# A change to a kernel

A Trainium2 kernel in raw Bass. Each change is traced through the code before it is run; then its result is given, and at the end why.

## The inputs

From the reference program:

~~~python
D_MODEL = 1024
BATCH = 1
SEQ = 256
DEPTH = 2
N_A_LAYERS = DEPTH // 2
N_B_LAYERS = DEPTH - N_A_LAYERS
POOL_WINDOWS = (2, 4, 8, 16)
N_POOL_GROUPS = len(POOL_WINDOWS)
POOL_GROUP = D_MODEL // N_POOL_GROUPS
HEAD_DIM = 64
N_HEADS = D_MODEL // HEAD_DIM
MOBA_BLOCK = 256
MOBA_TOPK = 3
Q_BLOCK = 128
NUM_BUCKETS = 32
MAX_DISTANCE = 128
D_FF = -(-8 * D_MODEL // (3 * 256)) * 256
EPS = 1e-6
N_MIXERS = 4
N_HEADS_GROUP = D_MODEL // (N_MIXERS * HEAD_DIM)
GROUP_WIDTH = N_HEADS_GROUP * HEAD_DIM
MIX_WIDTH = N_MIXERS * GROUP_WIDTH
Q_BLK = 128
GRID_W = 64
NA_ROWS = 8
NA_COLS = 16
DIFF_QK_DIM = HEAD_DIM // 2
DIL_PATTERNS = ((128, 1), (512, 4), (2048, 16))
MLA_Q_RANK = D_MODEL // 4
MLA_KV_RANK = D_MODEL // 8
MLA_NOPE = HEAD_DIM
MLA_ROPE = HEAD_DIM // 2
MLA_V = HEAD_DIM
ROPE_THETA = 10000.0
T5_BUCKETS = 32
T5_MAX_DIST = 1024
T5_HEADS = 2 * N_HEADS_GROUP
D_FF_2 = ((8 * D_MODEL + 3 * 256 - 1) // (3 * 256)) * 256
_drawn_inputs = setup_inputs
def setup_inputs(seed=0):
    out = dict(first_inputs(seed))
    for name, value in second_inputs(seed + 1).items():
        if name != "x":
            out[name + "_2"] = value
    return out
def setup_inputs(seed=0):
    import zlib
    import numpy as np
    out = dict(_drawn_inputs(seed))
    spreads = {}
    factors = {'kv_norm': 2.668, 'na_rpb_2': 4.45, 'mla_q_norm_2': 8.0, 'mla_kv_norm_2': 6.864}
    for name, (base, spread) in spreads.items():
        noise = np.random.default_rng([zlib.crc32(name.encode()), seed]).standard_normal(out[name].shape)
        drawn = base * np.exp(spread * noise) if base else spread * noise
        out[name] = __import__('jax').numpy.asarray(drawn.astype(out[name].dtype))
    for name, factor in factors.items():
        out[name] = (out[name] * factor).astype(out[name].dtype)
    return out
~~~

## The kernel

This version passes the check below. Parts that the changes do not touch are left out, as marked.

~~~python
import math
from contextlib import ExitStack
import numpy as np
import concourse.bass as bass
from concourse import mybir
F32 = mybir.dt.float32
F32R = mybir.dt.float32r
ALU = mybir.AluOpType
ACT = mybir.ActivationFunctionType
AX_X = mybir.AxisListType.X
P = 128
T = 256
D = 1024
TT = T // P
KC = D // P
HALF = 512
DFF = 2816
FB = 256
# ... lines 19 to 26 left out
HD = 64
NBUCKET = 32
SEQ_D = 2 * T
MLA_QR, MLA_KVR, ROPE = 256, 128, 32
# ... lines 31 to 96 left out
def moba_script():
    def unit(n):
        return [("unit", n), ("split", n + 2), ("proj", n)]
# ... lines 100 to 102 left out
    def S(*x):
        return [("S", i) for i in x] + [("N", i) for i in x]
    def TH(*x):
        return [("T", i) for i in x]
    def V(g):
        return [("V", 4 * g + h) for h in range(4)] + [("O", g)]
    s += S(0, 1) + unit(6) + TH(0, 1) + S(2, 3) + unit(7) + TH(2, 3) + V(0)
    s += S(4, 5) + unit(8) + TH(4, 5) + S(6, 7) + [("tile", 9, 0), ("split", 11)] + TH(6, 7) + V(1)
    s += S(8, 9) + [("tile", 9, 1), ("proj", 10)] + TH(8, 9) + S(10, 11) + [("unit", 11), ("split", 12), ("proj", 11)] + TH(10, 11) + V(2)
    s += S(12, 13) + [("unit", 12), ("split", 13), ("split", 14)] + TH(12, 13) + S(14, 15) + unit(13) + TH(14, 15) + V(3)
    s += unit(14) + [("unit", 15)]
    return s
def mix_script():
    s = []
    def unit(n):
        return [("unit", n), ("split", n + 2), ("proj", n)]
    def S(*x):
        return [("S", i) for i in x]
    def N(*x):
        return [("N", i) for i in x]
    def TH(*x):
        return [("T", i) for i in x]
    def V(*x):
        return [("V", i) for i in x]
    s += [("latent",), ("split", 2), ("latent_out",), ("split", 3)]
    s += unit(2) + [("near_low", 2), ("mla_T",)] + unit(3) + [("near_low", 3), ("mla_G",)] + unit(4)
    s += S(0, 1) + [("diff_low", 4)] + N(0, 1) + unit(5)
    s += TH(0, 1) + S(2, 3) + [("diff_low", 5)] + N(2, 3) + unit(6)
# ... lines 131 to 139 stand in the diff
    ctx = ExitStack()
    with ctx:
        def sb(name, shape, dt=F32):
            return ctx.enter_context(nc.sbuf_tensor(name, shape, dt))
        def sem(name):
            return ctx.enter_context(nc.semaphore(name))
# ... lines 146 to 149 left out
        xn = sb("xn", [P, TT, D])
# ... lines 151 to 153 left out
        o_hi = sb("o_hi", [P, KC + 2, T], F32R)
        o_lo = sb("o_lo", [P, KC + 2, T], F32R)
# ... lines 156 to 158 left out
        vg = sb("vg", [P, 2, TT, 4 * HD])
        bias = sb("bias", [P, 5120])
        pr = sb("pr", [P, 8, 2, T])
        pt = sb("pt", [P, 4, 2 * T])
        ident = sb("ident", [P, P])
        junk = sb("junk", [P, HALF], mybir.dt.bfloat16)
# ... lines 165 to 187 left out
        subln_s = sb("subln_s", [P, 2])
        mlag = sb("mlag", [P, 2, 3])
        wuq = sb("wuq", [P, 2, 4, P])
        wukv = sb("wukv", [P, 4, 2, HD])
# ... lines 192 to 194 left out
        gain_rows = xn[0:KC, 0, 0:P]
# ... lines 196 to 200 left out
        diff_lo = {4: xn[:, 1, 0:HALF].rearrange("p (c n) -> p c n", c=2), 5: xn[:, 1, HALF:D].rearrange("p (c n) -> p c n", c=2)}
# ... lines 202 to 208 left out
        gate32 = pr[:, 4, :, :]
        up32 = pr[:, 5, :, :]
        def lat(t):
            return xn[:, 0, t * LAT_W:(t + 1) * LAT_W]
# ... lines 213 to 218 stand in the diff
        bias_dil = bias[:, 1536:3072].rearrange("p (h k) -> p h k", h=4)
        bias_na = bias[:, 3072:5120].rearrange("p (q h k) -> p q h k", q=2, h=4)
        banks = ctx.enter_context(nc.psum_tensor("bank", [P, 8, HALF], F32))
        bank = [banks[:, i, :] for i in range(8)]
# ... lines 223 to 225 left out
        raw_in = [sem(f"raw_in{i}") for i in range(SLOTS)]
        hi_ready, lo_ready, units_used = sem("hi_ready"), sem("lo_ready"), sem("units_used")
        x_in = [sem("x_in0"), sem("x_in1")]
        small_in, scale_in, ident_in = sem("small_in"), sem("scale_in"), sem("ident_in")
        pool_w_in, pool_hi, pool_lo, pool_out = sem("pool_w_in"), sem("pool_hi"), sem("pool_lo"), sem("pool_out")
        gain_turned, gcol_ready, last_square = sem("gain_turned"), sem("gcol_ready"), sem("last_square")
        table_in, onehot_in = sem("table_in"), sem("onehot_in")
        layer_in = [sem("layer_in0"), sem("layer_in1")]
        gains_in = [sem("gains_in0"), sem("gains_in1")]
        band_in = sem("band_in")
        scratch_out, bias_in, bias2_in, na_in = sem("scratch_out"), sem("bias_in"), sem("bias2_in"), sem("na_in")
        na_ready = sem("na_ready")
        diff_low, diff_in = sem("diff_low"), [sem("diff_in%d" % k) for k in range(4)]
        near_low, near_in = sem("near_low"), sem("near_in")
        consts_set, pad_set, vec_done, vec_out = sem("consts_set"), sem("pad_set"), sem("vec_done"), sem("vec_out")
        x_ready, squares, msq_ready, rstd_ready = sem("x_ready"), sem("squares"), sem("msq_ready"), sem("rstd_ready")
        xn_ready, xT_ready, hT_hi, hT_lo = sem("xn_ready"), sem("xT_ready"), sem("hT_hi"), sem("hT_lo")
        acc_ready = sem("acc_ready")
        scaled_ready = sem("scaled_ready")
        gate_sum, up_sum = sem("gate_sum"), sem("up_sum")
        silu_ready, glu_ready, act_hi, act_ready = sem("silu_ready"), sem("glu_ready"), sem("act_hi"), sem("act_ready")
        act_tile0 = sem("act_tile0")
        gate_up_tile0, act_transposed = sem("gate_up_tile0"), sem("act_transposed")
        proj_out, pair_tile0 = sem("proj_out"), sem("pair_tile0")
        key_half, keys_out = sem("key_half"), sem("keys_out")
        scores, maxed, exped, summed, normed = sem("scores"), sem("maxed"), sem("exped"), sem("summed"), sem("normed")
        transposed, pt_ready, pv_done = sem("transposed"), sem("pt_ready"), sem("pv_done")
        out_hi, out_lo = sem("out_hi"), sem("out_lo")
        mla_sq, mla_ms, mla_rs, mla_lat, mla_t, mla_tT = (sem("mla_sq"), sem("mla_ms"), sem("mla_rs"),
                                                          sem("mla_lat"), sem("mla_t"), sem("mla_tT"))
# ... lines 256 to 261 stand in the diff
        NORM_X = {0: 0, 1: 1, 2: 2, 3: 2, 4: 3, 5: 4, 6: 5, 7: 6, 8: 7, 9: 8, 10: 9}
        XN_NO = {0: 0, 1: 1, 2: 2, 3: 3, 4: 4, 6: 5, 7: 6, 8: 7, 9: 8}
        HT_NO = {0: 0, 1: 1, 2: 2, 3: 3, 4: 4, 6: 5, 7: 6, 8: 7, 9: 8}
        ACC_NO = {1: 0, 2: 1, 3: 2, 4: 3, 6: 4, 7: 5, 8: 6, 9: 7}
        GAIN_SRC = {0: a["norm_mixer"][0], 1: a["norm_ffn"][0], 2: a["kv_norm"], 3: a["norm_mixer"][1],
# ... lines 267 to 269 left out
                  7: FFN_U[2] + 32, 8: MIX_U[1] + 14, 9: FFN_U[3] + 32}
        AFTER_FFN = (2, 4, 7, 9)
        def tile_no(v, t):
            return 8 + 2 * t + (v - 4) if v in (4, 5) else 2 * v + t
        def part_no(v, t, h):
# ... lines 275 to 283 stand in the diff
        T_BEFORE = {}
        freed = {i: i + 1 for i in range(16)}
        for l in range(2):
            i0, q0, _ = stage_items(l)
            nt = 0
            for ev in mix_script():
                if ev[0] == "T":
# ... lines 291 to 297 stand in the diff
        def down_from(tile, start, n):
            ap = tile[:, 0:n]
            return bass.AP(ap.tensor, ap.offset + start, [list(ap.ap[0]), [-1, n]])
        def mix_bank(n):
            return (6 if n in (2, 3) else 4) + n % 2
# ... lines 303 to 306 left out
        def pair_cols(n):
            low, high = slice(0, FB), slice(FB, 2 * FB)
            return (low, high) if slot_of(n) < slot_of(n + 1) else (high, low)
        def pair_of(w, n, kc):
            a_, b_ = sorted((slot_of(n), slot_of(n + 1)))
            return w[:, a_:b_ + 1:b_ - a_, kc * FB:(kc + 1) * FB]
        def k8(w, c0, width=FB):
# ... lines 314 to 342 left out
        def _(sp):
            def load(src, n, b=0, slot=None):
                if not (isinstance(n, int) and n < SLOTS and isinstance(b, int)):
                    sp.wait_ge(lo_ready, n - 2 + 3 * b)
# ... lines 347 to 388 left out
            sp.dma_start(pt[:, 0:2, :].rearrange("p a b -> p (a b)"), a["pool_scale"].broadcast_to([P, D])).then_inc(scale_in, 16)
# ... lines 390 to 465 left out
            for t in range(TT):
                for h in range(2):
                    sp.wait_ge(fin, 2 * t + h + 1)
                    sp.dma_start(ov[t][:, h * HALF:(h + 1) * HALF], xn[:, t, h * HALF:(h + 1) * HALF]).then_inc(stored, 16)
            sp.wait_ge(stored, 64)
        @block.gpsimd
        def _(pool):
# ... lines 473 to 475 left out
            pool.dma_start(ident[:, :], c["c_ident"]).then_inc(ident_in, 16)
# ... lines 477 to 493 left out
            def load_near(l, n):
# ... lines 495 to 497 left out
                for to, slot, parts in stacks:
                    for b, part in enumerate(parts):
                        for r in range(2):
                            pool.dma_start(to[HD * b:HD * b + HD, slot + r:slot + r + 3:2, :],
                                           part[HD * r:HD * r + HD].bitcast(F32R)).then_inc(near_in, 16)
# ... lines 503 to 509 left out
            def mix(l):
# ... lines 511 to 519 left out
                pool.wait_ge(scores, 16 + 20 * l + 6)
                load_diff(5, (10, 11), diff_in[1])
                pool.wait_ge(scores, 16 + 20 * l + 8)
# ... lines 523 to 542 left out
        def _(act):
            def split(n, b=0):
# ... lines 545 to 549 left out
                act.activation(whi[:, s, 0:w], raw[:, s, 0:w], ACT.Copy).then_inc(hi_ready, 1)
# ... lines 551 to 560 left out
            def h_out(j, t, h):
                dst = o_hi if j == 3 else h_hi
                act.wait_ge(xT_ready, 4 * (HT_NO[j] - 1) + 2 * t + h + 1)
                act.activation(dst[:, 4 * h:4 * h + 4, t * P:(t + 1) * P],
                               bank[2 * t + h][:, :].rearrange("p (c k) -> p c k", c=4), ACT.Copy).then_inc(hT_hi, 1)
# ... lines 566 to 579 left out
            def ffn(f):
                u0, e0, g0 = FFN_U[f], NB * f, (NB - 1) * f
                norm([1, 4, 7, 9][f], late_split=u0 + 1, by_tile=True)
                if f == 0:
                    act.wait_ge(vec_done, 1)
                    act.activation(vecs[0:24, :], bank[6][0:24, :], ACT.Copy).then_inc(vec_out, 1)
# ... lines 586 to 600 left out
                def first_act_hi():
                    act.wait_ge(act_transposed, f + 1)
                    act.activation(o_hi[:, 0:2, :], bank[ACC[2]][:, :].rearrange("p (c k) -> p c k", c=2), ACT.Copy).then_inc(act_hi, 1)
# ... lines 604 to 629 left out
            def proj_copy(no, n, dst, bk, scale=1.0):
                act.wait_ge(units_used, n + 1)
                act.activation(dst, bk, ACT.Copy, scale=scale).then_inc(proj_out, 1)
            def exps(i, item, biased, width0=T):
                act.wait_ge(maxed, i + 1)
                s = i % 8
                for q in range(2):
                    w = width0 if q == 0 else T
                    src = pr[:, s, q, 0:w] if biased else bank[i % 2][:, q * T:q * T + w]
                    e = act.activation(pr[:, s, q, 0:w], src, ACT.Exp, bias=negmax[:, s, q:q + 1],
                                       scale=-1.0 if biased else 1.0, accum_out=psumrow[:, s, q:q + 1])
                e.then_inc(exped, 1)
            def pt_copy(q, head, width):
                act.wait_ge(transposed, q + 1)
                if head >= 4:
                    act.wait_ge(pv_done, head - 3)
                act.activation(pt[:, head % 4, 0:width], bank[2 + q % 2][:, 0:width], ACT.Copy).then_inc(pt_ready, 1)
            def o_copy(no, nheads, bk, chunk):
                act.wait_ge(pv_done, nheads)
                act.activation(o_hi[:, chunk:chunk + 2, :], bank[bk][:, :].rearrange("p (c k) -> p c k", c=2),
                               ACT.Copy).then_inc(out_hi, 1)
            act.wait_ge(zeros_set, 1)
            act.activation(junk[:, 0:T], o_lo[:, 0, :].bitcast(F32), ACT.Square).then_inc(warmed, 1)
# ... lines 653 to 656 left out
            act.activation(gcol[:, :], bank[7][:, 0:KC], ACT.Copy).then_inc(gcol_ready, 1)
            def pool_whi(part):
                act.wait_ge((pool_w_in, raw_in[0])[part], 16)
                cols = slice(part * UNIT // 2, (part + 1) * UNIT // 2)
                act.activation(whi[:, 0, cols], raw[:, 0, cols], ACT.Copy).then_inc((pool_hi, hi_ready)[part], 1)
# ... lines 662 to 671 left out
            for ev in moba_script():
# ... lines 673 to 679 left out
                elif k == "proj" and ev[1] < 12:
                    n = ev[1]
                    bk = bank[6 if n == 2 else 4 + n % 2]
                    if n in MOBA_V:
                        if n == 10:
                            act.wait_ge(pv_done, 8)
# ... lines 686 to 690 left out
                        i.then_inc(proj_out, 2)
# ... lines 692 to 702 left out
            def mix(l):
                i0, q0, p0 = stage_items(l)
                hd0 = 16 + 16 * l
                u0 = MIX_U[l]
                if l == 0:
                    done = [16]
                    def next_square(src, t, h, acc):
                        act.wait_ge(squares, done[0])
                        act.activation(junk[:, :], src[:, t, h * HALF:(h + 1) * HALF], ACT.Square, scale=1.0 / 32,
# ... lines 712 to 718 left out
                    def square_scaled(t, h):
                        act.wait_ge(scaled_ready, 2 * t + h + 1)
                        next_square(xn, t, h, usq)
# ... lines 722 to 731 left out
                    for h in range(2):
                        h_out(6, 1, h)
                else:
                    norm(8, late_split=u0 + 1)
# ... lines 736 to 742 stand in the diff
                        bk = bank[mix_bank(n)]
                        if n < 11:
                            g, kind = MIX_PROJ[n]
                            par = (g + 1) % 2
                            dst = (kg, qg, vg)[kind][:, par].rearrange("p a b -> p (a b)")
# ... lines 748 to 751 left out
                            scale = 1.0
                            if kind == 1:
                                scale = (ROPE if g == 1 else HD) ** -0.5
                            if kind < 2 and g == 2:
                                act.wait_ge(scores, i0 + 8)
                            if kind == 2 and g:
                                act.wait_ge(pv_done, hd0 + 4 * g)
                            proj_copy(n, u0 + n, dst, bk[:, :], scale)
                    elif k == "latent_out":
                        act.wait_ge(squares, 4 * NORM_X[6 + 2 * l] + 4)
                        for t in range(TT):
# ... lines 763 to 766 left out
                            for part, (c0, width) in enumerate(((0, MLA_QR), (MLA_QR, MLA_KVR))):
                                if l or t or part:
                                    act.wait_ge(mla_sq, 4 * l + 2 * t + part)
                                act.activation(junk[:, 0:width], bank[4 + t][:, c0:c0 + width], ACT.Square, scale=width ** -0.5,
                                               accum_out=msm[:, t, part:part + 1]).then_inc(mla_sq, 1)
                    elif k == "mla_T":
                        act.wait_ge(small_in, 15 * 16)
                        act.wait_ge(mla_t, l + 1)
                        for cc in range(3):
                            e = act.activation(latT[:, cc, :], bank[cc // 2][:, (cc % 2) * T:(cc % 2 + 1) * T], ACT.Copy,
                                               scale=mlag[:, l, cc:cc + 1])
                        e.then_inc(mla_tT, 1)
                    elif k == "mla_G":
                        act.wait_ge(mla_g, 3 * l + 1)
                        for c2 in range(2):
                            act.activation(qall[0:HD, 2 * c2:2 * c2 + 2, :], bank[c2][0:HD, :].rearrange("p (c k) -> p c k", c=2),
                                           ACT.Copy, scale=MLA_D ** -0.5)
                        act.wait_ge(mla_g, 3 * l + 2)
                        for c2 in range(2):
                            act.activation(qall[0:HD, 4 + 2 * c2:6 + 2 * c2, :], bank[2 + c2][0:HD, :].rearrange("p (c k) -> p c k", c=2), ACT.Copy)
                        act.wait_ge(mla_g, 3 * l + 3)
                        act.activation(vg[:, 0].rearrange("p a b -> p (a b)"), bank[6][:, :], ACT.Copy).then_inc(mla_copied, 1)
                    elif k in ("S", "exps"):
                        exps(i0 + ev[1], ev[1], ev[1] >= 4)
# ... lines 791 to 805 stand in the diff
            mix(0)
            ffn(2)
            mix(1)
            ffn(3)
# ... lines 810 to 813 left out
        def _(dve):
# ... lines 815 to 819 left out
            def split(n, b=0):
# ... lines 821 to 823 left out
                dve.tensor_tensor(wlo[:, s, 0:w], raw[:, s, 0:w], whi[:, s, 0:w].bitcast(F32), ALU.subtract).then_inc(lo_ready, 1)
            def add_residual(version, t, h):
# ... lines 826 to 829 left out
                xs = x[:, t, h * HALF:(h + 1) * HALF]
# ... lines 831 to 854 left out
            def split_part(n, part, of):
# ... lines 856 to 861 left out
                if part == of - 1:
                    i.then_inc(lo_ready, 1)
# ... lines 864 to 902 left out
            def lambdas():
# ... lines 904 to 909 left out
                for l in range(2):
# ... lines 911 to 913 left out
                    dve.tensor_scalar(subln_s[:, l:l + 1], subln[:, l:l + 1], 1.0 - init, None, ALU.mult).then_inc(lam_done, 1)
                dve.wait_ge(lam_done, 2)
            def ffn(f):
                u0, e0, g0 = FFN_U[f], NB * f, (NB - 1) * f
                j = [1, 4, 7, 9][f]
                def pool_scale(t, h):
# ... lines 920 to 926 left out
                    dve.tensor_tensor(pool_y[:, no, :], bank[ACC[no]][:, :],
                                      pt[:, h, :], ALU.mult).then_inc(pool_out, 1)
# ... lines 929 to 985 left out
                def first_act_lo():
                    dve.wait_ge(act_hi, e0 + 1)
                    dve.tensor_tensor(o_lo[:, 0:2, :], bank[ACC[2]][:, :].rearrange("p (c k) -> p c k", c=2),
                                      o_hi[:, 0:2, :].bitcast(F32), ALU.subtract).then_inc(act_ready, 1)
# ... lines 990 to 1012 left out
                def last_glu():
# ... lines 1014 to 1019 left out
                    for t in range(TT):
                        tok = slice(t * P, (t + 1) * P)
                        i = dve.tensor_reduce(up3[:, :, tok], halves(2)[:, :, tok, :], AX_X, ALU.add)
                        if t == 0:
                            then_wait(i)
                            then_wait(dve.tensor_tensor(act3[:, :, tok], sil3[:, :, tok], up3[:, :, tok], ALU.mult))
                            then_wait(dve.tensor_copy(o_hi[:, 0:2, tok], act3[:, :, tok]))
                        else:
# ... lines 1028 to 1031 left out
                            dve.tensor_copy(o_hi[:, 0:2, tok], act3[:, :, tok]).then_inc(act_hi, 1)
# ... lines 1033 to 1062 left out
            def maxima(i, biases, width0=T):
                s = i % 8
                dve.wait_ge(scores, i + 1)
                if i >= 8:
                    dve.wait_ge(transposed, T_BEFORE[i])
                if biases is None:
                    dve.tensor_reduce(negmax[:, s, :], bank[i % 2][:, :].rearrange("p (q k) -> p q k", q=2), AX_X,
                                      ALU.max, negate=True).then_inc(maxed, 1)
# ... lines 1071 to 1075 left out
                e.then_inc(maxed, 1)
# ... lines 1077 to 1092 left out
            def o_low(no, bk, chunk):
                dve.wait_ge(out_hi, no + 1)
                dve.tensor_tensor(o_lo[:, chunk:chunk + 2, :], bank[bk][:, :].rearrange("p (c k) -> p c k", c=2),
                                  o_hi[:, chunk:chunk + 2, :].bitcast(F32), ALU.subtract).then_inc(out_lo, 1)
            dve.memset(o_lo[:, 0:2, :].bitcast(F32), 0.0).then_inc(zeros_set, 1)
# ... lines 1098 to 1123 left out
            def pool_wlo(part):
                dve.wait_ge((pool_hi, hi_ready)[part], 1)
                cols = slice(part * UNIT // 2, (part + 1) * UNIT // 2)
                dve.tensor_tensor(wlo[:, 0, cols], raw[:, 0, cols], whi[:, 0, cols].bitcast(F32),
                                  ALU.subtract).then_inc((pool_lo, lo_ready)[part], 1)
# ... lines 1129 to 1139 left out
            for ev in moba_script():
# ... lines 1141 to 1153 left out
                elif k == "proj" and ev[1] in MOBA_K:
                    n = ev[1]
                    g = MOBA_K.index(n)
                    if g >= 2:
                        dve.wait_ge(scores, 4 * g - 4)
# ... lines 1159 to 1177 left out
            def final_norm_1():
                gx, gz = gains[:, 1, :], gains[:, 0, :]
                def scaled(t, h):
# ... lines 1181 to 1185 left out
                    dve.tensor_tensor(xn[:, t, cols], x[:, t, cols], gx[:, cols], ALU.mult).then_inc(scaled_ready, 1)
# ... lines 1187 to 1228 left out
            def mix(l):
                i0, q0, p0 = stage_items(l)
                u0 = MIX_U[l]
                if l == 0:
                    final_norm_1()
                else:
# ... lines 1235 to 1241 stand in the diff
                            if t == 0:
                                dve.wait_ge(small_in, 15 * 16)
                                dve.wait_ge(latent_tile0, l + 1)
                            dve.wait_ge(mla_sq, 4 * l + 2 * t + 2)
# ... lines 1246 to 1258 left out
                    elif k == "mla_T":
                        dve.wait_ge(mla_t, l + 1)
                        if l:
                            dve.wait_ge(scores, i0 - 16)
# ... lines 1263 to 1277 left out
                    elif k in ("S", "scores"):
# ... lines 1279 to 1290 left out
                        maxima(i0 + i, b)
                    elif k == "N":
                        i = ev[1]
                        second = 8 <= i < 16 and i % 2
                        normal(i0 + i, T, neglam[:, l:l + 1] if second else None)
                    elif k == "near_low":
                        n = ev[1]
                        dve.wait_ge(proj_out, p0 + n - 1)
                        dve.scalar_tensor_tensor(out=near_lo[l][n].bitcast(F32R).rearrange("p a b -> p (a b)"), in0=bank[mix_bank(n)][:, :],
                                                 scalar=1.0 if n == 2 else HD ** -0.5,
                                                 in1=near_hi[n].rearrange("p a b -> p (a b)"),
                                                 op0=ALU.mult, op1=ALU.subtract).then_inc(near_low, 1)
                    elif k == "diff_low":
                        n = ev[1]
                        dve.wait_ge(proj_out, p0 + n - 1)
                        dve.scalar_tensor_tensor(out=diff_lo[n].bitcast(F32R).rearrange("p a b -> p (a b)"), in0=bank[mix_bank(n)][:, :],
# ... lines 1307 to 1309 left out
                    elif k == "diff_stats":
                        dve.wait_ge(d_sq, l + 1)
                        dve.tensor_reduce(dsq[:, :], dsquare.rearrange("p (g n) -> p g n", n=HD), AX_X, ALU.add).then_inc(d_red, 1)
                        dve.wait_ge(d_red, l + 1)
# ... lines 1314 to 1325 stand in the diff
                    elif k == "O_lo":
                        g = ev[1]
                        o_low(OUT_HI[l][g], [6, 7, None, 0][g], MIX_OUT_CHUNK[g])
            mix(0)
# ... lines 1330 to 1339 left out
        def _(pe):
# ... lines 1341 to 1344 left out
            def w8(n):
                s = slot_of(n)
                return tuple(w[:, s, 0:KC * FB].rearrange("p (k n) -> p k n", k=KC) for w in (whi, wlo))
# ... lines 1348 to 1377 left out
            def first_feature_major(n, bk, src, j):
                hi, lo = w8(n)
                pe.wait_ge(lo_ready, n + 1)
# ... lines 1381 to 1396 left out
            def latents(u0, j, done):
                pe.wait_ge(hi_ready, u0 + 2)
                latent_pass(u0, 0, h_hi, whi, range(KC), first=True, j=j)
                pe.wait_ge(lo_ready, u0 + 1)
# ... lines 1401 to 1407 left out
                pe.wait_ge(lo_ready, u0 + 2)
# ... lines 1409 to 1423 left out
            def first_pair(n, bks, j, tile0_done):
# ... lines 1425 to 1429 left out
                pe.wait_ge(lo_ready, n + 1)
# ... lines 1431 to 1435 left out
                pe.wait_ge(lo_ready, n + 2)
# ... lines 1437 to 1440 left out
            def last_two_by_tile(n, chunks, ready, j):
                for t in range(TT):
                    for i in range(2):
                        if t == 0:
                            pe.wait_ge(lo_ready, n + i + 1)
                            pe.wait_ge(out_lo, ready[i])
# ... lines 1447 to 1449 left out
            def token_major(n, bk, col, width, t, src, wcols):
                hi, lo = w8(n)
                for kc in range(KC):
                    mm = three(bank[bk][:, col:col + width], src[0][:, kc, t * P:(t + 1) * P], src[1][:, kc, t * P:(t + 1) * P],
                               hi[:, kc, wcols], lo[:, kc, wcols], kc == 0, kc == KC - 1)
                return mm
# ... lines 1456 to 1468 left out
            def used(bump):
                bump.then_inc(units_used, 1)
# ... lines 1471 to 1479 left out
            H = (h_hi, h_lo)
# ... lines 1481 to 1493 left out
            pe.transpose(bank[7][:, 0:KC], gain_rows, ident[0:KC, 0:KC]).then_inc(gain_turned, 1)
# ... lines 1495 to 1506 left out
            for t, g in ((0, 0), (1, 0), (0, 1), (1, 1), (0, 2), (0, 3), (1, 2), (1, 3)):
                if t == 0:
                    if g % 2 == 0:
                        pe.wait_ge((pool_lo, lo_ready)[g // 2], 1)
# ... lines 1511 to 1525 left out
            def ffn(f):
# ... lines 1527 to 1531 left out
                if f == 0:
# ... lines 1533 to 1539 left out
                    pe.wait_ge(lo_ready, u0 + 1)
# ... lines 1541 to 1543 left out
                    pe.wait_ge(lo_ready, u0 + 2)
# ... lines 1545 to 1555 left out
                def gate_up(b, off):
                    for u, summed in enumerate((gate_sum, up_sum)):
                        pe.wait_ge(lo_ready, u0 + 3 * b + u)
# ... lines 1559 to 1563 left out
                def down(b, par, k, first=False, last=False):
                    pe.wait_ge(act_ready, e0 + b + 1)
                    pe.wait_ge(lo_ready, k + 1)
# ... lines 1567 to 1577 left out
                for t in range(TT):
                    if t == 0:
                        pe.wait_ge(act_ready, e0 + b)
                    pe.wait_ge(lo_ready, u0 + 2 + 3 * b + t)
# ... lines 1582 to 1584 left out
                    if t == 0:
                        pe.wait_ge(act_tile0, f + 1)
                        pe.wait_ge(lo_ready, u0 + 3 + 3 * b)
# ... lines 1588 to 1592 left out
            def scores_of(i, q, k, causal, bank_free):
# ... lines 1594 to 1598 left out
                mm.then_inc(scores, 1)
            def near_scores(i, h, bank_free):
# ... lines 1601 to 1605 left out
                mm.then_inc(scores, 1)
            def transpose_head(q, i, causal):
                if q >= 2:
                    pe.wait_ge(pt_ready, q - 1)
# ... lines 1610 to 1617 left out
            def head_out(head, q, h, bk, v, causal):
                pe.wait_ge(pt_ready, q + 1)
                rows = slice((h % 2) * HD, (h % 2) * HD + HD)
                c0 = (h // 2) * T
                p = pt[:, head % 4, :]
                pe.matmul(bank[bk][rows, c0:c0 + T], v[:, 0, h * HD:(h + 1) * HD], p[:, 0:T], start=True, stop=False)
                if causal:
                    mm = pe.matmul(bank[bk][rows, c0 + P:c0 + T], v[:, 1, h * HD:(h + 1) * HD], p[:, T:T + P], start=False, stop=True)
                else:
                    mm = pe.matmul(bank[bk][rows, c0:c0 + T], v[:, 1, h * HD:(h + 1) * HD], p[:, T:2 * T], start=False, stop=True)
                mm.then_inc(pv_done, 1)
# ... lines 1629 to 1633 left out
            for ev in moba_script():
# ... lines 1635 to 1637 left out
                elif k == "tile":
# ... lines 1639 to 1642 left out
                    else:
                        pe.wait_ge(proj_out, 6)
                        pe.wait_ge(lo_ready, MOBA_U + n + 2)
                        value_tile(MOBA_U + n, 5, 0).then_inc(pair_tile0, 1)
                elif k == "unit":
                    n = ev[1]
                    u = MOBA_U + n
                    if n < 14:
                        pe.wait_ge(lo_ready, u + 1)
# ... lines 1652 to 1656 left out
                    elif n == 3:
                        pe.wait_ge(proj_out, 2)
                        used(first_feature_major(u, 5, O, 3))
                    elif n in MOBA_K:
                        if n == 6:
                            pe.wait_ge(proj_out, 4)
# ... lines 1663 to 1665 left out
                        else:
                            pe.wait_ge(proj_out, 8)
                            pe.wait_ge(out_lo, 2)
                        key_part(u, 0).then_inc(key_half, 1)
                        used(key_part(u, 1))
                    elif n < 12:
                        pe.wait_ge(proj_out, {4: 2, 5: 3, 7: 5}[n])
# ... lines 1673 to 1675 left out
                    elif n < 14:
                        if n == 12:
                            pe.wait_ge(proj_out, 8)
                            pe.wait_ge(keys_out, 4)
                        for t in range(TT):
                            pe.wait_ge(out_lo, 3 if n == 12 and t else n - 11)
# ... lines 1682 to 1685 left out
                elif k == "S":
# ... lines 1687 to 1689 left out
                    pe.wait_ge(proj_out, (3, 4, 5, 6)[g])
# ... lines 1691 to 1695 left out
                elif k == "V":
                    i = ev[1]
                    g = i // 4
                    if i % 4 == 0:
                        pe.wait_ge(proj_out, 2 if g < 2 else 8)
                        if g == 1:
                            pe.wait_ge(keys_out, 3)
                        if g == 2:
                            pe.wait_ge(out_lo, 1)
                        if g == 3:
                            pe.wait_ge(maxed, 16)
                    head_out(i, i, i % 4, 0 if g == 3 else 6 + g % 2, vg[:, g % 2], True)
            ffn(1)
            def mix(l):
                i0, q0, p0 = stage_items(l)
                hd0 = 16 + 16 * l
# ... lines 1712 to 1715 left out
                nt = 0
                t_of = {}
                for ev in mix_script():
                    k = ev[0]
                    if k == "unit":
# ... lines 1721 to 1723 left out
                        if 1 <= n < 13:
                            pe.wait_ge(lo_ready, u + 1)
                        if 4 <= n < 11:
                            pe.wait_ge(proj_out, p0 + n - 3)
# ... lines 1728 to 1737 left out
                        elif n < 13:
                            if n == 11:
                                pe.wait_ge(proj_out, p0 + 9)
                                pe.wait_ge(d_n, l + 1)
                                pe.wait_ge(out_lo, OUT_LO[l][1] + 1)
                            else:
                                pe.wait_ge(out_lo, OUT_LO[l][1] + 1)
# ... lines 1745 to 1776 left out
                    elif k in ("S", "scores"):
# ... lines 1778 to 1783 left out
                        else:
                            g = 0 if i < 8 else 1 if i < 16 else 2
                            pe.wait_ge(proj_out, p0 + 3 * g + 2)
                            par = (g + 1) % 2
                            if g == 1:
                                part = (i - 8) // 2
                                pe.wait_ge(diff_in[part], 16 * (32, 8, 8, 16)[part] * (l + 1))
                                q, kk = o_hi[:, DIFF_SLOT[i - 8], :], o_lo[:, DIFF_SLOT[i - 8], :]
                            else:
                                h = i % 4
                                rows = slice((h % 2) * HD, (h % 2) * HD + HD)
                                q, kk = qg[rows, par, h // 2, :], kg[rows, par, h // 2, :]
                        if 4 <= i < 8:
                            pe.wait_ge(near_in, 16 * 12 * (l + 1))
                            near_scores(i0 + i, i - 4, exped if i < 6 else maxed)
                        else:
                            scores_of(i0 + i, q, kk, False, exped if 2 <= i < 6 else maxed)
                    elif k == "T":
# ... lines 1802 to 1809 stand in the diff
                    elif k == "V":
                        h = ev[1]
                        g = h // 4
                        par = g % 2
                        if h % 4 == 0:
                            if g:
                                pe.wait_ge(proj_out, p0 + (5, 6, 9)[g - 1])
                            if g == 2:
# ... lines 1818 to 1844 stand in the diff
            ffn(3)
_INS = ["x", "norm_mixer", "norm_ffn", "pool_w", "pool_scale", "kv_norm", "w_kv", "w_q", "w_o", "rel_bias",
        "w_gate_up", "w_down", "final_norm", "attn_norm_2", "w_in_2", "na_rpb_2", "diff_lambda_2",
        "diff_subln_2", "mla_q_norm_2", "w_uq_2", "mla_kv_norm_2", "w_ukv_2", "t5_table_2", "w_o_2",
# ... lines 1849 to 1869 left out
~~~

## The check

Each version is built for the chip and then run in the instruction-level simulator with its race detector on. The run must end, and the outputs must be finite and agree with the reference within bounds. A version can fail by a data race, a semaphore race, a deadlock, NaN or inf, wrong values, a read of memory that it has not written, or a refusal by the build. The simulator fills memory that was never written with NaN and refuses most reads of bytes that still belong to an earlier tile. The race detector takes semaphore waits and drains, with what follows from them, as order. Queue order serves between TensorE's matmuls and transposes, except in the row-tile case below; on another engine it does not order a compute instruction's write after an earlier compute instruction's read, whatever the distance. It also counts as data races, when nothing orders them, two engines on one PSUM bank and 32-partition quadrant, reads included; two matmuls from different row tiles of one tiling mode into one bank and quadrant; and two Pool instructions in which different Q7 cores both read or both write the same 16 partitions, the cores being counted from each operand's start partition. A wait on an engine's compute instruction covers its earlier compute instructions. Most reads of SBUF or PSUM bytes last written under another tensor's name are refused, padding included.

## Change 1, to the kernel above

~~~diff
--- before.py
+++ after.py
@@ -131,9 +131,10 @@
     s += TH(2, 3) + S(4, 5) + V(0, 1, 2, 3) + [("O", 0)] + S(6, 7) + N(4, 5) + [("O_lo", 0)] + N(6, 7) + unit(7)
     s += TH(4, 5) + S(8, 9) + TH(6, 7) + V(4, 5) + S(10, 11) + N(8, 9, 10, 11) + unit(8)
     s += TH(8, 9) + S(12, 13) + V(6, 7) + [("O", 1)] + V(8, 9) + S(14, 15) + N(12, 13) + [("O_lo", 1)] + N(14, 15) + unit(9)
-    s += TH(10, 11) + [("scores", 16), ("scores", 17)] + V(10, 11) + [("diff_stats",), ("exps", 16), ("exps", 17)] + N(16, 17) + [("diff_norm",)] + unit(10)
-    s += [("diff_T",)] + S(18, 19) + N(18, 19) + TH(12) + unit(11)
-    s += TH(13, 14) + V(12, 13) + TH(15) + unit(12)
+    s += TH(10, 11) + [("scores", 16), ("scores", 17)] + V(10, 11) + [("diff_copy",), ("exps", 16), ("exps", 17)] + N(16, 17)
+    s += [("tile", 10, 0), ("diff_turn",), ("tile", 10, 1), ("diff_stats",), ("high", 12), ("proj", 10), ("diff_norm",)]
+    s += S(18, 19) + TH(12) + [("low", 12)] + N(18, 19) + unit(11)
+    s += [("diff_T",)] + TH(13, 14) + V(12, 13) + TH(15) + unit(12)
     s += V(14, 15) + [("O", 3), ("O_lo", 3)] + unit(13) + [("unit", 14)]
     return s
 def bass_two_stacks(nc, a, c, out):
@@ -213,6 +214,7 @@
         latT = xn[:, 1, 0:768].rearrange("p (c t) -> p c t", c=3)
         ropet = pt[:, 2:4, :]
         dno = xn[:, 0, 0:HALF]
+        dfm = xn[:, 1, 0:HALF]
         dsquare = xn[:, 0, HALF:D]
         bias_moba = bias[:, 0:16 * T].rearrange("p (h k) -> p h k", h=16)
         bias_diff = bias[:, 0:4 * 384].rearrange("p (h k) -> p h k", h=4)
@@ -256,6 +258,7 @@
         latent_tile0 = sem("latent_tile0")
         mla_g, mla_rope, mla_qk, mla_copied = sem("mla_g"), sem("mla_rope"), sem("mla_qk"), sem("mla_copied")
         d_sq, d_red, d_ms, d_rs, d_n = sem("d_sq"), sem("d_red"), sem("d_ms"), sem("d_rs"), sem("d_n")
+        d_copied, d_turned, d_back, d_hi = sem("d_copied"), sem("d_turned"), sem("d_back"), sem("d_hi")
         lam_r, lam_x, lam_done, vchain = sem("lam_r"), sem("lam_x"), sem("lam_done"), sem("vchain")
         pool_d, rpb_in, ones_set, zeros_set, warmed = sem("pool_d"), sem("rpb_in"), sem("ones_set"), sem("zeros_set"), sem("warmed")
         fin, stored = sem("fin"), sem("stored")
@@ -275,9 +278,8 @@
             return 2 * tile_no(v, t) + h
         OUT_HI = [{0: 4, 1: 5, 3: 6}, {0: 7, 1: 8, 3: 9}]
         OUT_LO = [[4, 5, 6, 7], [8, 9, 10, 11]]
-        T_DIFF = 12
         def stage_items(layer):
-            return 16 + 20 * layer, 16 + 17 * layer, 8 + 9 * layer
+            return 16 + 20 * layer, 16 + 16 * layer, 8 + 9 * layer
         def item_of_head(h):
             return h if h < 8 else 8 + 2 * (h - 8) if h < 12 else h + 4
         KEY_BANKS = {2: (6, 7), 6: (4, 7), 8: (4, 7), 11: (5, 7)}
@@ -291,7 +293,7 @@
                     first = item_of_head(ev[1])
                     for i in range(first, first + (2 if 8 <= ev[1] < 12 else 1)):
                         freed[i0 + i] = q0 + nt + 1
-                if ev[0] in ("T", "diff_T"):
+                if ev[0] == "T":
                     nt += 1
         for i in range(8, 56):
             T_BEFORE[i] = freed[i - 8]
@@ -736,7 +738,7 @@
                 nt = 0
                 for ev in mix_script():
                     k = ev[0]
-                    if k == "split":
+                    if k in ("split", "high"):
                         split(u0 + ev[1])
                     elif k == "proj":
                         n = ev[1]
@@ -791,15 +793,17 @@
                     elif k == "T":
                         pt_copy(q0 + nt, hd0 + ev[1], 2 * T)
                         nt += 1
+                    elif k == "diff_copy":
+                        act.wait_ge(pv_done, hd0 + 12)
+                        act.activation(dfm, bank[6][:, :], ACT.Copy).then_inc(d_copied, 1)
                     elif k == "diff_stats":
-                        act.wait_ge(pv_done, hd0 + 12)
-                        act.activation(dsquare, bank[6][:, :], ACT.Square, scale=HD ** -0.5).then_inc(d_sq, 1)
+                        act.wait_ge(d_turned, l + 1)
+                        act.activation(dsquare, bank[7][:, :], ACT.Square, scale=HD ** -0.5).then_inc(d_sq, 1)
                     elif k == "diff_T":
-                        act.wait_ge(transposed, q0 + nt + 1)
+                        act.wait_ge(d_back, l + 1)
                         act.wait_ge(lam_done, 2)
-                        act.activation(o_hi[:, 2:4, :], bank[2 + (q0 + nt) % 2][:, :].rearrange("p (c k) -> p c k", c=2),
-                                       ACT.Copy, scale=subln_s[:, l:l + 1]).then_inc(pt_ready, 1)
-                        nt += 1
+                        act.activation(o_hi[:, 2:4, :], bank[1][:, :].rearrange("p (c k) -> p c k", c=2),
+                                       ACT.Copy, scale=subln_s[:, l:l + 1]).then_inc(d_hi, 1)
                     elif k == "O":
                         g = ev[1]
                         o_copy(OUT_HI[l][g], hd0 + 4 * g + 4, [6, 7, None, 0][g], MIX_OUT_CHUNK[g])
@@ -1235,7 +1239,7 @@
                     mixer_norm()
                 for ev in mix_script():
                     k = ev[0]
-                    if k == "split" and ev[1] < 16:
+                    if k in ("split", "low") and ev[1] < 16:
                         split(u0 + ev[1])
                     elif k == "latent_out":
                         for t in range(TT):
@@ -1314,12 +1318,11 @@
                         dve.tensor_scalar(dms[:, :], dsq[:, :], EPS, None, ALU.add).then_inc(d_ms, 1)
                     elif k == "diff_norm":
                         dve.wait_ge(d_rs, l + 1)
-                        dve.tensor_tensor(dno.rearrange("p (g n) -> p g n", n=HD), bank[6][:, :].rearrange("p (g n) -> p g n", n=HD),
+                        dve.tensor_tensor(dno.rearrange("p (g n) -> p g n", n=HD), bank[7][:, :].rearrange("p (g n) -> p g n", n=HD),
                                           drs[:, :].unsqueeze(2).broadcast_to([P, 8, HD]), ALU.mult).then_inc(d_n, 1)
                     elif k == "diff_T":
-                        q = q0 + T_DIFF
-                        dve.wait_ge(pt_ready, q + 1)
-                        dve.scalar_tensor_tensor(out=o_lo[:, 2:4, :].rearrange("p a b -> p (a b)"), in0=bank[2 + q % 2][:, :],
+                        dve.wait_ge(d_hi, l + 1)
+                        dve.scalar_tensor_tensor(out=o_lo[:, 2:4, :].rearrange("p a b -> p (a b)"), in0=bank[1][:, :],
                                                  scalar=subln_s[:, l:l + 1],
                                                  in1=o_hi[:, 2:4, :].bitcast(F32).rearrange("p a b -> p (a b)"),
                                                  op0=ALU.mult, op1=ALU.subtract).then_inc(out_lo, 1)
@@ -1802,8 +1805,6 @@
                         h = ev[1]
                         item = h if h < 8 else 8 + 2 * (h - 8) if h < 12 else h + 4
                         pe.wait_ge(normed, i0 + item + (2 if 8 <= h < 12 else 1))
-                        if nt == T_DIFF + 2:
-                            pe.wait_ge(out_lo, OUT_LO[l][2] + 1)
                         transpose_head(q0 + nt, i0 + item, False)
                         t_of[h] = q0 + nt
                         nt += 1
@@ -1818,27 +1819,31 @@
                                 pe.wait_ge(out_lo, OUT_LO[l][0] + 1)
                             if g == 3:
                                 pe.wait_ge(maxed, i0 + 20)
-                        if g == 2:
-                            pe.wait_ge(pt_ready, t_of[h] + 1)
-                            p = pt[:, (hd0 + h) % 4, :]
-                            for qt in range(2):
-                                for kt in range(2):
-                                    mm = pe.matmul(bank[6][:, qt * T + (h % 4) * HD:qt * T + (h % 4 + 1) * HD],
-                                                   p[:, kt * T + qt * P:kt * T + (qt + 1) * P],
-                                                   vg[:, par, kt, (h % 4) * HD:(h % 4 + 1) * HD], start=(kt == 0), stop=(kt == 1))
-                            mm.then_inc(pv_done, 1)
-                        else:
-                            head_out(hd0 + h, t_of[h], h % 4, [6, 7, None, 0][g], vg[:, par], False)
+                        head_out(hd0 + h, t_of[h], h % 4, [6, 7, 6, 0][g], vg[:, par], False)
+                    elif k == "tile":
+                        n, t = ev[1:]
+                        if t == 0:
+                            pe.wait_ge(lo_ready, u0 + n + 1)
+                            pe.wait_ge(proj_out, p0 + n - 3)
+                        mm = token_major(u0 + n, mix_bank(n), t * FB, FB, t, H, slice(0, FB))
+                        if t:
+                            used(mm)
+                    elif k == "diff_turn":
+                        pe.wait_ge(d_copied, l + 1)
+                        pe.wait_ge(out_lo, OUT_LO[l][1] + 1)
+                        for qt in range(2):
+                            for cc in range(2):
+                                mm = pe.transpose(bank[7][:, qt * T + cc * P:qt * T + (cc + 1) * P],
+                                                  dfm[:, cc * T + qt * P:cc * T + (qt + 1) * P], ident[:, :])
+                        mm.then_inc(d_turned, 1)
                     elif k == "diff_T":
                         pe.wait_ge(d_n, l + 1)
-                        q = q0 + nt
-                        pe.wait_ge(pt_ready, q - 1)
+                        pe.wait_ge(maxed, i0 + 20)
                         for cc in range(2):
                             for qt in range(2):
-                                mm = pe.transpose(bank[2 + q % 2][:, cc * T + qt * P:cc * T + (qt + 1) * P],
+                                mm = pe.transpose(bank[1][:, cc * T + qt * P:cc * T + (qt + 1) * P],
                                                   dno[:, qt * T + cc * P:qt * T + (cc + 1) * P], ident[:, :])
-                        mm.then_inc(transposed, 1)
-                        nt += 1
+                        mm.then_inc(d_back, 1)
             mix(0)
             ffn(2)
             mix(1)
~~~

### Trace

1. The hunks in diff order:
- mix_script: adds `diff_copy`, `tile`, `diff_turn`, `high`, `low`; moves `diff_T` after unit 11.
- `dfm = xn[:, 1, 0:HALF]`: an alias of xn.
- Four semaphores: d_copied, d_turned, d_back, d_hi.
- T_DIFF goes; q0 becomes 16+16*layer; only "T" counts in the T_BEFORE table.
- ScalarE: `high`; `diff_copy` bank 6 to dfm; Square from bank 7; `diff_T` bank 1 to o_hi[2:4].
- VectorE: `low`; diff_norm reads bank 7; `diff_T` reads bank 1.
- TensorE: the out_lo wait at T_DIFF+2 goes; V group 2 uses head_out; adds `tile` and `diff_turn`; `diff_T` writes bank 1.

2. Transpose counts. The script's T heads are 0..15, so 16 per layer. Layer 0 has q 16..31 and layer 1 has 32..47. ScalarE increments pt_ready 16 times and TensorE increments transposed 16 times per layer, because diff_T now uses d_back and d_hi on both. Head 0 of layer 1 waits transposed 33, which is 16+16+1. The counts agree.

3. Is a pr slot freed too early? Local item 18 (slot 2) waits for the transpose of item 10, which is head 9, index 9; T9 precedes S(18,19) on TensorE. Item 19 is the same. In layer 1, local item 0 is 36, and item 28 is local 12, head 10. The table is built from the same script. Closed.

4. Layout of V for heads 8..11. head_out with h%4 = 0..3 writes rows (h%2)*64 and columns (h//2)*256 of bank 6, features by tokens. `p[:, 0:T]` with v tile 0 and `p[:, T:2*T]` with v tile 1 are the same kt halves that the removed loop indexed. Head 10's start=True clears bits in bank 6, quadrants 0 and 1, where head 8's group has already closed; the Trainium skill's PSUM page says that only bits are cleared, not data. It increments pv_done once per head, so hd0+12 is reached after head 11.

5. The turn. For qt=1, cc=0 it reads dfm[:, 128:256], features 0..127 of tokens 128..255, into bank 7 columns 256..383. For qt=0, cc=1 it reads dfm[:, 256:384] into 128..255. The result is token rows, [qt][256 features]. diff_norm's eight groups of 64 are (qt, head), as in the removed layout. diff_T turns dno[:, qt*256+cc*128] into bank 1 column cc*256+qt*128, the unchanged index with a different bank. All operands are F32, SBUF to PSUM.

6. Can diff_copy overwrite live bytes in xn[:, 1, 0:512]? diff_lo[4] lay there, read by Pool DMAs. TensorE waits all four diff_in parts, (32,8,8,16)*16*(l+1), before items 8..15, and V(10,11) follows T10 and T11, whose items come later. pv_done hd0+12 carries that to ScalarE. latT was read by TensorE for mla_G, earlier on its queue, so the same wait covers it. The exact split of the diff DMAs is left out.

7. Who next writes dfm's bytes? The next norm writes xn from VectorE. diff_turn's read ends before d_turned, ScalarE's Square follows, then d_sq, and VectorE waits d_sq. A wait orders the reuse.

8. Bank 6: before V(8), the printed wait on OUT_LO[l][0]+1 shows O and O_lo finished. After diff_copy, unit 11 waits d_n l+1, which follows d_turned and d_copied.
Bank 7: diff_turn waits OUT_LO[l][1]+1, which follows ScalarE's O 1 through out_hi. Square waits d_turned. diff_norm waits d_rs, after VectorE itself waited d_sq, so the two readers do not overlap. S(18,19) use banks 0 and 1, T12 uses 2 or 3, tile 10 uses 4, and unit 11 waits d_n. No collision.

9. Bank 1: local item 19 writes it, and VectorE's maximum is its only reader because exps of items from 4 up read pr. diff_T waits maxed i0+20, which is local item 19. ScalarE waits d_back, VectorE waits d_hi. V(12) takes bank 0. Could units 12 to 14 touch bank 1? The transposes of heads 13 to 15 run before them on banks 2 and 3, and O 3 sits in bank 0; their destination lines are left out. The next norm's use of bank 1 comes after VectorE's residual work, in queue after its own out_lo work.

10. Is the removed out_lo wait missed? It protected diff_T's bank 2 or 3. That bank no longer holds diff data; transpose_head's `pt_ready, q - 1` guards the pt copies two back. T14 (q0+14) waits q0+13, which is head 12's copy.

11. Tile 10. mix_bank(10)=4. Its last user is projection 8; proj_out p0+7 is n=8, as n=2 gives p0+1. lo_ready u0+11 is unit 10's split. Tile 0 fills columns 0..255 and tile 1 fills 256..511; tile 1's first flag clears bits after tile 0 is complete. units_used is bumped once, after t=1. The copy to vg[:, 1] waits units_used u0+11 and pv_done hd0+8, the last near head. vg's [t, 256] order matches. That MIX_PROJ[10] is the dilated value follows from V group 3 waiting p0+9.

12. Split 12. ScalarE casts before projection 10; VectorE subtracts after the maxima of 18 and 19. Both keep index order, 11, 12, 13, so hi_ready and lo_ready stay aligned. SP's load of 15 waits lo_ready from this split, which needs nothing from load 15.

13. A cycle? TensorE: V11, tile 10/0, turn, tile 10/1, S18, S19, T12, unit 11, diff_T. ScalarE: copy, exps 16 and 17, Square, high 12, projection 10, exps 18 and 19, T12 copy, split 13, diff_T. VectorE: O_lo 1, maxima and N 16 and 17, stats, diff_norm, maxima 18 and 19, low 12, N 18 and 19, split 13, diff_T. The turn needs d_copied, which needs only V11. Unit 11 needs proj_out p0+9 and d_n, both produced without unit 11. T12 needs N16, already earlier. d_rs's producer is left out (not in the printed ScalarE branches); its input d_ms needs no later event. No cycle shows.

14. Does unit 11 read the diff output, now produced later? It waits only OUT_LO[l][1]+1 (6 in layer 0), before the diff value 7; unit 12 likewise. The last pair waits ready values. VectorE still emits out_lo for group 1, diff, group 3, so 6, 7, 8 hold. o_hi[2:4] slots were read as diff scores before d_back.

15. The new semaphores rise once per layer and each wait is l+1; nothing clears them. Each has one producer.

16. Every traced access closes. The riskiest new one is ScalarE's write of dfm over diff_lo and latT, closed by `act.wait_ge(pv_done, hd0 + 12)` behind the diff_in waits. Left-out lines with a stale count of 17 remain the residual risk. The forecast is a pass.

Verdict before the run: it passes the check (chance of passing: 85 in 100).

### Result

The version passed the check. It also gave the right result on a Trainium2 chip.

## Why change 1 passed

A near version deadlocked:

~~~text
DeadlockException: Deadlock detected!
simulate(): machine quiescent with 29 timeline(s) still parked — deadlock:
  Core 0: ACT waits for PE, PE waits for ACT.
  The program has branches, so an instruction said to be still to come may never run.
  Core 0: ACT is stuck at I-1642 (EventSemaphore, just before kernel.py:648): transposed (Sem169) is 33 and must be >= 34. PE I-7364 (Matmult, kernel.py:1618) would add 1, but comes 3 instructions after I-7361, where PE is stuck; 14 more instructions would add to it.
  Core 0: PE is stuck at I-7361 (Matmult, kernel.py:1618): pt_ready (Sem170) i
~~~

From that version to this one:

~~~diff
--- before.py
+++ after.py
@@ -280,5 +280,5 @@
         OUT_LO = [[4, 5, 6, 7], [8, 9, 10, 11]]
         def stage_items(layer):
-            return 16 + 20 * layer, 16 + 17 * layer, 8 + 9 * layer
+            return 16 + 20 * layer, 16 + 16 * layer, 8 + 9 * layer
         def item_of_head(h):
             return h if h < 8 else 8 + 2 * (h - 8) if h < 12 else h + 4
~~~

The change takes `diff_T` off the shared `transposed`/`pt_ready` numbering: it now uses `d_back` and `d_hi`, and no longer does `nt += 1`. Each mixer layer therefore adds 16 to that numbering instead of 17. The easiest place to break was the base of that numbering. The line that keeps it right is `return 16 + 20 * layer, 16 + 16 * layer, 8 + 9 * layer`.

Layer 0 uses q 16..31 and leaves `transposed` and `pt_ready` at 32. In layer 1 q0 is 32, so head 0's copy waits for 33, which its own transpose supplies.

The near version kept `17 * layer`, so q0 was 33. Its first transpose passed `pe.wait_ge(pt_ready, q - 1)` at 32 and raised `transposed` to 33. `act.wait_ge(transposed, q + 1)` in `pt_copy` then wanted 34, as the message says. The next transpose, q 34, wanted `pt_ready` 33, which only that copy could give. The message cuts off the `pt_ready` numbers, so these two are derived. Its "would add 1" plus "14 more" are heads 1..15.

The deciding rule comes from the code: a wait on a running count needs a base equal to the increments already made. The moved data is held by `act.wait_ge(pv_done, hd0 + 12)`, `pe.wait_ge(d_copied, l + 1)` and `pe.wait_ge(maxed, i0 + 20)`.

The trace in hindsight. The forecast was right. Step 2 decided it: 16 transposes per layer, and a first wait of 33 in layer 1. That is exactly the count the near version missed.

Step 14 is false where it says of unit 11 "It waits only OUT_LO[l][1]+1". The `n == 11` branch also waits `proj_out` at `p0 + 9` and `d_n` at `l + 1`, as step 8 partly says. Step 3's "slot 2" holds for layer 0 only: `s = i % 8` gives slot 6 for local item 18 of layer 1 (item 54), which leaves its conclusion unchanged.

Step 6 (the split of the diff DMAs), step 7 (the next norm's writes), step 9 (units 12 to 14 and the next norm on bank 1), step 13 (the producer of `d_rs`) and step 14 (the diff slots) rested on left-out lines. The pass settles that the checker finds no race or cycle there, and that no stale count of 17 in the left-out lines makes the check fail. The separate chip run gave the right result.

To carry over. When a step is taken off a shared running semaphore count, recount the increments per layer and compare every later layer's base with them, on the producer, on the consumer and in any table built from the same script.
